# A change to a kernel

A Trainium2 kernel in raw Bass. Each change is traced through the code before it is run; then its result is given, and at the end why.

## The inputs

From the reference program:

~~~python
D_MODEL = 1024
BATCH = 1
SEQ = 256
DEPTH = 2
GRID_W = 64
CTX_LEN = 256
HEAD_DIM = 64
MIX_HEADS = D_MODEL // HEAD_DIM
A_Q_HEADS = MIX_HEADS // 2
A_KV_HEADS = A_Q_HEADS // 4
B_Q_HEADS = MIX_HEADS - A_Q_HEADS
B_KV_HEADS = B_Q_HEADS // 4
WINDOW = 128
BLOCK = 128
NA_ROWS = 8
NA_COLS = 16
NA_QCOLS = 16
NA_KCOLS = NA_QCOLS + NA_COLS
C_HEADS = D_MODEL // (2 * HEAD_DIM)
C_V_DIM = 2 * HEAD_DIM
D_FF = 4 * D_MODEL
ROPE_THETA = 10000.0
EPS = 1e-6
A_QW = A_Q_HEADS * HEAD_DIM
A_KVW = A_KV_HEADS * HEAD_DIM
B_QW = B_Q_HEADS * HEAD_DIM
B_KVW = B_KV_HEADS * HEAD_DIM
EVEN_WIDTHS = (A_QW, A_KVW, A_KVW, B_QW, B_KVW, B_KVW)
EVEN_IN = A_QW + 2 * A_KVW + B_QW + 2 * B_KVW
EVEN_OUT = A_QW + B_QW
C_QKW = C_HEADS * 2 * HEAD_DIM
C_VW = C_HEADS * C_V_DIM
ODD_IN = 2 * C_QKW + C_VW
A_HEADS = 6
A_NOPE = 64
A_ROPE = 32
A_V = 64
Q_LORA = 768
KV_LORA = 256
B_HEADS = 6
DILATED_PATTERNS = ((128, 1), (512, 4), (2048, 16))
C_HEADS_2 = 4
IDX_HEADS = 8
IDX_DIM = 64
def setup_inputs(seed=0):
    out = dict(first_inputs(seed))
    for name, value in second_inputs(seed + 1).items():
        if name != "x":
            out[name + "_2"] = value
    return out
def setup_inputs(seed=0):
    import zlib
    import numpy as np
    out = dict(_drawn_inputs(seed))
    spreads = {}
    factors = {'norm1_g': 5.11,
     'a_sink': 8.0,
     'b_rpb': 8.0,
     'lam_q1': 8.0,
     'lam_k1': 3.142,
     'lam_q2': 3.138,
     'subln_g': 6.192,
     'b_ada_2': 5.642,
     'q_norm_g_2': 8.0,
     'kv_norm_g_2': 8.0}
    for name, (base, spread) in spreads.items():
        noise = np.random.default_rng([zlib.crc32(name.encode()), seed]).standard_normal(out[name].shape)
        drawn = base * np.exp(spread * noise) if base else spread * noise
        out[name] = jnp.asarray(drawn.astype(out[name].dtype))
    for name, factor in factors.items():
        out[name] = (out[name] * factor).astype(out[name].dtype)
    return out
~~~

## The kernel

This version passes the check below. Parts that the changes do not touch are left out, as marked.

~~~python
import math
from contextlib import ExitStack
import concourse.bass as bass
import numpy as np
from concourse import mybir
F32 = mybir.dt.float32
F32R = mybir.dt.float32r
ALU = mybir.AluOpType
ACT = mybir.ActivationFunctionType
AX = mybir.AxisListType
P = 128
D = 1024
KT = D // P
N = 256
SLOTS = 4
# ... lines 16 to 22 stand in the diff
TAKEN = -3.0e38
TOPK = 64
LAM_INIT = 0.8 - 0.6 * math.exp(-0.3)
ALPHA = 4 ** 0.25
C_ID, C_ONE = 0, 128
C_COS, C_SIN, C_COSM, C_SINM = 256, 512, 768, 1024
C_WIN, C_CAU = 1280, 1792
C_END = 2176
# ... lines 31 to 37 left out
U_L0_MLP = U_L0_OUT + KT
MLP_UNITS = QUARTERS * 16
U_L1 = U_L0_MLP + MLP_UNITS
# ... lines 41 to 44 left out
B2_FM1 = 9
B2_FM2 = 14
B2_UNITS = B2_FM1 + B2_FM2 + 6 + KT + 5 + 1 + 1 + KT
UNITS = U_B2 + 2 * B2_UNITS
# ... lines 49 to 60 stand in the diff
AC_D, AC_S, AC_B, AC_END = 0, 8, 16, 32
LOADED = 3
def program(nc, wall, aall, const, prm, xin, rpb, ali, out):
    with ExitStack() as top:
# ... lines 65 to 67 left out
        def sem(name):
            if name not in sems:
                sems[name] = top.enter_context(nc.semaphore(name))
            return sems[name]
        ps = top.enter_context(nc.psum_tensor("ps", [P, 8, 512], F32))
        X = sb("X", [P, KT, 2 * N])
        raw = sb("raw", [P, SLOTS, 1024])
        whi = sb("whi", [P, SLOTS, 1024], F32R)
        wlo = sb("wlo", [P, SLOTS, 1024], F32R)
        wk1 = sb("wk1", [P, 4, 512])
        wk2 = sb("wk2", [P, 4, 512])
        RS = sb("RS", [P, 512])
        VR = sb("VR", [P, 2, 4])
        LS = sb("LS", [P, 3, 2])
        cst = sb("cst", [P, C_END])
        par = sb("par", [P, P_END])
        ada = sb("ada", [P, 3, 3 * 48])
# ... lines 85 to 91 left out
        ident = cst[:, C_ID:C_ID + P]
        ones = cst[:, C_ONE:C_ONE + P]
        E = wk1[:, :, :].rearrange("p (g r) n -> p g r n", g=2)
        PT = wk2[:, :, :].rearrange("p (g r) n -> p g r n", g=2)
        SQ = wk1
        Y = wk2[:, 0:2, :]
        RA = RS[:, :].rearrange("p (g n) -> p g n", g=2)
        OS = RS[:, :].rearrange("p (g n) -> p g n", g=4)
# ... lines 100 to 105 stand in the diff
        Hh = sb("Hh", [P, KT, 2 * N], F32R, b1)
        Hl = sb("Hl", [P, KT, 2 * N], F32R, b1)
        aring = sb("aring", [P, ADA_SLOTS, 1024], F32, b1)
        SB = sb("SB", [P, 3, 1024], F32, b1)
        AC = sb("AC", [P, AC_END], F32, b1)
        AR = sb("AR", [P, 2, P], F32, b1)
        pick = sb("pick", [P, 4], F32, b1)
        scs = sb("scs", [P, KT, 32], F32, b1)
# ... lines 114 to 143 left out
        AL = sb("AL", [P, 10, 384], F32, b2)
# ... lines 145 to 152 left out
        class Norm:
            def __init__(self, src, n, T, width, streams, dst, eps=1e-6, keep=None, ready=None,
                         direct=False):
# ... lines 156 to 159 left out
                self.ready = ready
                self.direct = direct
        def adacol(s, v, t):
            return ada[:, v, 48 * s + t:48 * s + t + 1]
        def xt(k, T):
            return X[:, k, 0:T]
# ... lines 166 to 168 left out
        Hdx = (lambda k: Hh[:, k, 0:N], lambda k: Hl[:, k, 0:N])
        Gd = (lambda k: Gh[:, k, :], lambda k: Gl[:, k, :])
        def counted(name, base):
# ... lines 172 to 178 stand in the diff
                            ready=counted("mlp_added", 25))
        norms["l1b"] = Norm(xt, 8, 256, D, [(0, *mod(6, 1, 0, 24))], Hdx, ready=counted("out_added", 8))
        norms["fin"] = Norm(xt, 8, 256, D, [(0, *mod(8, 2, 2, 0))], Gd, ready=counted("mlp_added", 57), keep=(14, None))
        for l in range(2):
            norms[f"q{l}"] = Norm(lambda k, T: PQ[:, k, 0:T], 6, 256, 768,
                                  [(0, lambda k, l=l: par[:, P_QN + 6 * l + k:P_QN + 6 * l + k + 1], None)],
                                  (lambda k: CQh[:, k, :], lambda k: CQl[:, k, :]),
                                  ready=lambda k: [])
            norms[f"kv{l}"] = Norm(lambda k, T: PQ[:, 6 + k, 0:T], 2, 256, 256,
                                   [(0, lambda k, l=l: par[:, P_KVN + 2 * l + k:P_KVN + 2 * l + k + 1], None)],
                                   (lambda k: CQh[:, 6 + k, :], lambda k: CQl[:, 6 + k, :]),
                                   ready=lambda k: [], direct=True)
            norms[f"ln{l}"] = Norm(xt, 8, 256, D, [(0, lambda k: SC[:, 9, k:k + 1], lambda k: SC[:, 13, k:k + 1])]
                                   if l == 0 else [], Gd if l == 0 else None, eps=1e-5,
                                   ready=counted("out_added", 16 + 8 * l), keep=(15, 16))
        order = ["l0a", "l0b", "l1a", "l1b", "fin", "q0", "kv0", "ln0", "q1", "kv1", "ln1"]
# ... lines 195 to 205 left out
        class Proj:
            outs = 0
            ropes = 0
            def __init__(self, u0, tiles):
# ... lines 210 to 212 left out
                Proj.ropes += sum(t.rope is not None for t in tiles)
            def rope_index(self, i):
                return self.r0 + sum(t.rope is not None for t in self.tiles[:i])
# ... lines 216 to 225 left out
        ROPE = {"q": (0, 128, C_COS, C_SIN), "m": (64, 128, C_COSM, C_SINM), "r": (0, 128, C_COSM, C_SINM),
# ... lines 227 to 300 left out
        J_L0 = (0, len(jobs))
# ... lines 302 to 310 left out
        for l in range(2):
            j0 = len(jobs)
            for i in range(3):
                jobs.append(Job(
# ... lines 315 to 318 left out
                    bias=two(cst[:, C_CAU:C_CAU + 384], 384),
                    v=(lambda p, kt, r, i=i: VA[:, kt, 64 * (2 * i + r):64 * (2 * i + r) + 64]),
                    dst=(Gh[:, i, :], Gl[:, i, :]), gate=GT[:, i, :]))
            for i in range(3):
                jobs.append(Job(
                    q=(lambda p, r, i=i: QZ[rows(r), i, P * p:P * p + P]),
                    k=(lambda p, r, i=i: KQ[rows(r), i, 0:KLEN[p]]), parts=KLEN,
                    bias=AL[:, 2 * i:2 * i + 2, :],
                    v=(lambda p, kt, r, i=i: V2[:, kt, N + 64 * (2 * i + r):N + 64 * (2 * i + r) + 64]),
                    dst=(Gh[:, 3 + i, :], Gl[:, 3 + i, :]), gate=GT[:, 3 + i, :]))
            for i in range(2):
                jobs.append(Job(
                    q=(lambda p, r, i=i: QZ[rows(r), 3 + i, P * p:P * p + P]),
                    k=(lambda p, r, i=i: KQ[rows(r), 3 + i, 0:KLEN[p]]), parts=KLEN,
                    bias=AL[:, 6 + 2 * i:8 + 2 * i, :],
                    v=(lambda p, kt, r, i=i: V2[:, kt, 640 * (1 - i) + 64 * r:640 * (1 - i) + 64 * r + 64]),
                    dst=(Gh[:, 6 + i, :], Gl[:, 6 + i, :]), gate=GT[:, 6 + i, :]))
            J_B2.append((j0, len(jobs)))
        GJOB = {g: n for n, g in enumerate(g for g in range(len(jobs)) if jobs[g].gate is not None)}
        HL = {}
        for g in range(len(jobs)):
            HL[g] = sum(1 for j in jobs[:g + 1] if not j.diff)
        block = top.enter_context(nc.Block())
        for l in range(2):
            norms[f"q{l}"].ready = lambda k, l=l: [("proj_out", p_a[l].o0 + 9), ("rope_out", p_a[l].r0 + 1)]
        @block.sync
        def _(sp):
            def weight(u, slot):
                if not isinstance(u, int) or u >= SLOTS:
                    sp.wait_ge(sem("w_lo"), u - (SLOTS - 1))
                src = wall[u] if isinstance(u, int) else wall[bass.ds(u, 1), :, :].rearrange("a p n -> p (a n)")
                sp.dma_start(raw[:, slot, :], src).then_inc(sem(f"w_landed{slot}"), 16)
            def ada_unit(a, slot):
                if not isinstance(a, int) or a >= ADA_SLOTS:
                    sp.wait_ge(sem("a_used"), a - (ADA_SLOTS - 1))
                src = aall[a] if isinstance(a, int) else aall[bass.ds(a, 1), :, :].rearrange("a p n -> p (a n)")
                sp.dma_start(aring[:, slot, :], src).then_inc(sem(f"a_landed{slot}"), 16)
            def mlp_loads(u0, ada=False):
                def quarter(it, steps):
# ... lines 358 to 364 stand in the diff
                    quarter(0, ADA_FIRST)
                with sp.Fori(1 if ada else 0, QUARTERS) as it:
                    quarter(it, ADA_STEPS if ada else ("",) * 16)
            sp.dma_start(par[:, :], prm).then_inc(sem("par_landed"), 16)
            sp.dma_start(cst[:, 0:C_COS], const[:, 0:C_COS]).then_inc(sem("cst_landed"), 16)
            for k in range(0, KT, 4):
                sp.dma_start(X[:, k:k + 4, :], xin[:, k:k + 4, :]).then_inc(sem(f"x_landed{k // 4}"), 16)
            for a in range(2):
                ada_unit(a, a)
            for u in range(FIRST):
# ... lines 375 to 386 stand in the diff
                for _ in range((ADA_L0[u - 6] if u >= 6 else 0) + (ADA_JOBS if u == 17 else 0)):
# ... lines 388 to 394 stand in the diff
            mlp_loads(U_L0_MLP + LOADED, ada=True)
            for u in range(U_L1 + LOADED, U_L1_MLP):
                weight(u, u % SLOTS)
            mlp_loads(U_L1_MLP)
            for u in range(U_B2, UNITS):
                weight(u, u % SLOTS)
                if u == U_B2 + 8:
                    sp.wait_ge(sem("mlp_added"), 65)
                if 0 <= u - (U_B2 + 8) < 10:
                    h = u - (U_B2 + 8)
                    sp.dma_start(AL[:, h, :], ali[:, h, :]).then_inc(sem("ali_landed"), 16)
                if u == U_B2 + B2_UNITS + 8:
                    sp.wait_ge(sem("m_done"), J_B2[0][1])
                if 0 <= u - (U_B2 + B2_UNITS + 8) < 4:
                    h = 6 + u - (U_B2 + B2_UNITS + 8)
                    sp.dma_start(AL[:, h, :], ali[:, h, :]).then_inc(sem("ali_landed"), 16)
            for k in range(0, KT, 2):
                sp.wait_ge(sem("finished"), k + 2)
                sp.dma_start(out[:, k:k + 2, :], X[:, k:k + 2, 0:N]).then_inc(sem("stored"), 16)
            sp.wait_ge(sem("stored"), 16 * KT // 2)
        @block.scalar
        def _(act):
            def split_hi(u, slot, lap):
                act.wait_ge(sem(f"w_landed{slot}"), 16 * lap)
                if not isinstance(u, int) or u >= SLOTS:
                    act.wait_ge(sem("w_used"), u - (SLOTS - 1))
                act.activation(whi[:, slot, :], raw[:, slot, :], ACT.Copy).then_inc(sem("w_hi"), 1)
            def ahead(u):
                if u + AHEAD < UNITS:
                    v = u + AHEAD
                    split_hi(v, v % SLOTS, v // SLOTS + 1)
            def ada_rows(k):
# ... lines 427 to 433 stand in the diff
                    ins = act.activation(n.dst[0](k)[:, c0:c0 + N], M[:, k % 2, c0:c0 + N], ACT.Identity, bias=shift(k))
                ins.then_inc(sem("nhi"), 1)
            def square(n, k):
                for name, value in n.ready(k):
                    act.wait_ge(sem(name), value)
                t = n.t0 + k
                if t >= 4:
                    act.wait_ge(sem("sq_used"), t - 3)
                act.activation(SQ[:, t % 4, 0:n.T], n.src(k, n.T), ACT.Square).then_inc(sem("sq"), 1)
            def squares(n):
                for k in range(n.n):
                    square(n, k)
            def his(n):
                for k in range(n.n):
                    act.wait_ge(sem("modded"), n.t0 + k + 1)
                    for c0, _, shift in n.streams:
                        c1 = min(c0 + N, n.T)
                        o, m = n.dst[0](k)[:, c0:c1], M[:, (n.t0 + k) % 2, c0:c1]
                        if shift is None:
                            ins = act.activation(o, m, ACT.Copy)
# ... lines 454 to 456 left out
            def evac(pr, i):
# ... lines 458 to 460 left out
                if t.rope is None:
                    act.activation(t.dst, bank[:, 0:t.T], ACT.Copy, scale=t.scale).then_inc(sem("proj_out"), 1)
                    return
                r = pr.rope_index(i)
                lo, hi, _, _ = ROPE[t.rope]
                if r >= 2:
                    act.wait_ge(sem("rope_out"), r - 1)
                ins = act.activation(wk1[lo:hi, r % 2, 0:N], bank[lo:hi, 0:N], ACT.Copy, scale=t.scale)
                if t.rest is not None:
                    rest = bank[0:64, 0:N] if t.rope == "m" else bank[:, N:2 * N]
                    ins = act.activation(t.rest, rest, ACT.Copy, scale=t.scale)
                ins.then_inc(sem("proj_out"), 1)
            def evac_v(u, o0, dsts):
                act.wait_ge(sem("w_used"), u + 1)
                for t, dst in enumerate(dsts):
                    src = v_place(o0, t) if dst.shape[1] == N else ps[:, (o0 + t) % 4, 0:dst.shape[1]]
                    act.activation(dst, src, ACT.Copy).then_inc(sem("proj_out"), 1)
# ... lines 478 to 491 left out
            def attend(j0, j1, begun=0):
                for s in range(j0, j1 + (7 if jobs[j0].diff else 6)):
# ... lines 494 to 507 left out
                    if j0 <= s - 4 < j1:
# ... lines 509 to 516 left out
                        else:
                            if g - 2 >= j0:
                                act.wait_ge(sem("o_m"), HL[g - 2])
                            n = N if jobs[g].tile is not None else P * jobs[g].np
                            act.activation(RA[:, g % 2, 0:n], ps[:, 6 + g % 2, N:N + n], ACT.Copy)\
                               .then_inc(sem("row_out"), 1)
                    if j0 <= s - 5 < j1 and not jobs[s - 5].diff:
                        g = s - 5
                        act.wait_ge(sem("o_m"), HL[g])
                        act.activation(jobs[g].dst[0], MO[:, g % 2, 0:P * jobs[g].np], ACT.Copy).then_inc(sem("o_hi"), 1)
                    if j0 + begun <= s < j1:
                        exps(s)
            def mlp(u0, h0, T, n):
                def quarter(it, last=None):
                    for j in range(16):
                        v = u0 + j + AHEAD
                        split_hi(16 * it + v, v % SLOTS, 4 * it + (v // SLOTS + 1))
                        if j < 8:
                            act.wait_ge(sem("w_used"), 16 * it + (u0 + j + 1))
                            act.wait_ge(sem("hid"), 8 * it + (h0 + j + 1))
                            act.activation(Y[:, j % 2, 0:T], ps[:, HID_BANKS[j % 4], 0:T], ACT.Relu).then_inc(sem("hid_r"), 1)
                            act.wait_ge(sem("hid_r"), 8 * it + (h0 + j + 1))
                            act.activation(HIDh[:, j, 0:T], Y[:, j % 2, 0:T], ACT.Square).then_inc(sem("hid_h"), 1)
                        elif last and j > 8:
# ... lines 541 to 543 left out
                with act.Fori(0, QUARTERS - 1) as it:
                    quarter(it)
# ... lines 546 to 550 left out
                        square(n, i - 1)
                square(n, KT - 1)
            act.wait_ge(sem("par_landed"), 16)
            act.activation(stp[:, 0, :, :], par[:, P_CV:P_CV + 24].rearrange("p (k v) -> p k v", v=3), ACT.Exp,
# ... lines 555 to 565 stand in the diff
                first_hi(norms["l0a"], k)
            for i in range(FIRST - 1):
                ahead(U_L0 + i + 1)
                evac(p_l0, i)
            evac(p_l0, FIRST - 1)
            for i in range(FIRST, L0_FM):
# ... lines 572 to 578 left out
            attend(*J_L0, begun=2)
            out_proj(U_L0_OUT, norms["l0b"])
            his(norms["l0b"])
            mlp(U_L0_MLP, 0, 512, norms["l1a"])
# ... lines 583 to 599 left out
            for l in range(2):
# ... lines 601 to 606 left out
                act.activation(KX[64:128, :], KK[0:64, :], ACT.Copy).then_inc(sem("ki_shift"), 1)
# ... lines 608 to 631 left out
                for i in range(KT):
# ... lines 633 to 637 left out
                    act.activation(GT[:, i, :], bank, ACT.Copy, scale=0.5).then_inc(sem("proj_out"), 1)
# ... lines 639 to 644 left out
                for i in range(3):
                    act.activation(KN[:, i, :], ps[:, (p_uk[l] + i) % 4, 0:N], ACT.Copy).then_inc(sem("proj_out"), 1)
                ahead(u0 + 43)
                evac_v(u0 + 43, V_UV[l], [VA[:, t, :] for t in range(2)])
                act.wait_ge(sem("sb_done"), l + 1)
# ... lines 650 to 659 left out
        def _(dve):
# ... lines 661 to 672 left out
            def ada_cols(k):
                dve.wait_ge(sem("ada_tr"), k + 1)
                dve.tensor_scalar(ada[:, 0:2, k], ps[:, 5, 0:2], par[:, P_AB + k:P_AB + k + 1], None, ALU.add)
                dve.tensor_scalar(SC[:, 0:2, k], ps[:, 5, 2:4], SC[:, 17, k:k + 1], par[:, P_N1 + k:P_N1 + k + 1],
                                  ALU.add, ALU.mult).then_inc(sem("ada_ready"), 1)
# ... lines 678 to 706 left out
            def ada_bias(lo, hi):
                for v in range(2):
                    ins = dve.tensor_tensor(ada[:, v, lo:hi], ada[:, v, lo:hi], par[:, P_AB + lo:P_AB + hi], ALU.add)
                link(ins)
            def ada_dots(it, j):
                first = isinstance(it, int)
                steps, lead = (ADA_FIRST, ADA_ROWS) if first else (ADA_STEPS, ADA_LEAD)
                before = "".join(steps[:j])
                for n, kind in enumerate(steps[j]):
                    p = len(before) + n
                    sofar = before + steps[j][:n]
                    seen = sofar.count(kind)
                    slot = (lead + p) % ADA_SLOTS
                    w = aring[:, slot, :]
                    dve.wait_ge(sem(f"a_landed{slot}"), 4 * ADA_TURN * it + 16 * ((lead + p) // ADA_SLOTS + 1))
                    if kind == "g":
                        c = 40 + seen
                        at = [(v, ada[:, v, c:c + 1], par[:, P_AB + c:P_AB + c + 1]) for v in range(2)]
                    else:
                        at = [(v, AC[:, c + seen:c + seen + 1], 0.0)
                              for v, c in {"d": [(0, AC_D), (1, AC_D + 4)], "s": [(0, AC_S)], "b": [(2, AC_B)]}[kind]]
                    for v, to, start in at:
                        ins = dve.tensor_tensor_reduce(ps[:, 6:8, :].rearrange("p b n -> p (b n)"), w, SB[:, v, :], 1.0,
                                                       start, ALU.mult, ALU.add, to)
                        if len(at) > 1 and v == 0:
                            ins.then_inc(sem("a_dots"), 1)
                            pairs = sofar.count("g") + sofar.count("d") + 1
                            dve.wait_ge(sem("a_dots"), 4 * it + ((0 if first else 8) + pairs))
                    ins.then_inc(sem("a_used"), 1)
                    dve.wait_ge(sem("a_used"), ADA_TURN * it + (lead + p + 1))
            def ada_sums(it):
# ... lines 738 to 743 left out
                dve.wait_ge(sem("ada_ready"), it + (ADA_GROUPS + 1))
# ... lines 745 to 750 left out
            def variance(n):
                dve.wait_ge(sem("sq_used"), n.t0 + n.n)
# ... lines 753 to 759 left out
            def deviation(n):
                dve.wait_ge(sem("sq_used"), n.t0 + n.n)
# ... lines 762 to 807 left out
            def rope(pr, i):
                t = pr.tiles[i]
                r = pr.rope_index(i)
                lo, hi, _, sines = ROPE[t.rope]
# ... lines 812 to 818 left out
                dve.tensor_tensor(t.dst, wk1[lo:hi, r % 2, N:2 * N], swapped, ALU.add).then_inc(sem("rope_out"), 1)
            def steps(pr, lo, hi):
# ... lines 821 to 850 left out
            def attend(j0, j1, begun=0):
                for s in range(j0, j1 + 4):
# ... lines 853 to 878 left out
                    if j0 <= s - 4 < j1 and jobs[s - 4].diff:
# ... lines 880 to 884 left out
                        dve.tensor_tensor_reduce(MO[:, g % 2, P:2 * P], o, o, 1.0, 0.0, ALU.mult,
                                                 ALU.add, small[:, g % 4, 13:14]).then_inc(sem("sub_sq"), 1)
                    if j0 <= s - 4 < j1 and not jobs[s - 4].diff:
# ... lines 888 to 890 left out
                        if j.gate is None:
                            dve.wait_ge(sem("row_out"), HL[g])
                        else:
                            dve.wait_ge(sem("row_gated"), GJOB[g] + 1)
                        if g - 2 >= j0:
                            dve.wait_ge(sem("o_lo"), HL[g - 2])
                            if jobs[g - 2].tile is not None:
                                ada_col(jobs[g - 2].tile, 6 + g % 2)
                        dve.tensor_tensor(MO[:, g % 2, 0:n], ps[:, 6 + g % 2, 0:n], RA[:, g % 2, 0:n], ALU.mult)\
                           .then_inc(sem("o_m"), 1)
            def index_heads(l, p):
# ... lines 902 to 904 left out
                for h in (2 * p, 2 * p + 1):
                    dve.wait_ge(sem("proj_out"), O_IX[l] + h + 1)
                    for t in range(2):
                        sl = slice(KOFF[t], KOFF[t] + KLEN[t])
                        base = IX[:, sl] if h else cst[:, C_CAU + KOFF[t]:C_CAU + KOFF[t] + KLEN[t]]
                        ins = dve.scalar_tensor_tensor(IX[:, sl], RI(h)[:, sl], WI[:, t, h:h + 1], base,
                                                       ALU.mult, ALU.add)
# ... lines 912 to 915 left out
            def topk_round(l, p):
# ... lines 917 to 923 left out
                if p == TOPK // 8 - 1:
                    dve.tensor_scalar(SEL, IX[:, :], -2.0e38, NEG, ALU.is_gt, ALU.mult).then_inc(sem("sel_done"), 1)
            def add_out(u0, o0, add, steps=None):
                for i in range(KT):
                    ahead(u0 + i)
                    if steps:
                        ada_tiles(steps + i)
                    dve.wait_ge(sem("w_used"), u0 + i + 1)
                    add(i, ps[:, i % 4, :]).then_inc(sem("out_added"), 1)
            def gated(s, t0, T):
                def add(i, bank):
                    for v in range(T // N):
                        x = X[:, i, N * v:N * v + N]
                        ins = dve.scalar_tensor_tensor(x, bank[:, N * v:N * v + N], adacol(s, v, t0 + i), x,
                                                       ALU.mult, ALU.add)
                    return ins
                return add
            def mlp(u0, h0, T, s, ada=False):
                def quarter(it):
                    def lo(j):
                        dve.wait_ge(sem("hid_h"), 8 * it + (h0 + j + 1))
                        dve.tensor_tensor(HIDl[:, j, 0:T], M[:, j % 2, 0:T], HIDh[:, j, 0:T].bitcast(F32),
                                          ALU.subtract).then_inc(sem("hid"), 1)
# ... lines 947 to 954 stand in the diff
                            dve.tensor_tensor(M[:, j % 2, 0:T], Y[:, j % 2, 0:T], Y[:, j % 2, 0:T], ALU.mult)\
                               .then_inc(sem("hid_a"), 1)
                            dve.wait_ge(sem("hid_a"), 8 * it + (h0 + j + 1))
                            lo(j)
                        else:
# ... lines 960 to 965 stand in the diff
                    quarter(0)
                with dve.Fori(1 if ada else 0, QUARTERS) as it:
                    quarter(it)
            dve.memset(scs[:, :, :], 0.0).then_inc(sem("dve_link"), 1)
# ... lines 970 to 975 left out
            link(dve.tensor_scalar(stp[:, 1, :, :], stp[:, 0, :, :], 1.0, None, ALU.add))
            link(dve.reciprocal(stp[:, 0, :, :], stp[:, 1, :, :]))
            dve.tensor_tensor(scs[:, :, 0:3], par[:, P_CV:P_CV + 24].rearrange("p (k v) -> p k v", v=3),
# ... lines 979 to 986 left out
            dve.tensor_scalar(SC[:, 17, :], par[:, P_AB + 8:P_AB + 16], 1.0, None, ALU.add)
            link(dve.tensor_scalar(SC[:, 16, :], par[:, P_LNB:P_LNB + 8], ALPHA, None, ALU.mult))
            dve.wait_ge(sem("lam_e"), 1)
            link(dve.tensor_tensor(lam[:, 4:5], lam[:, 3:4], lam[:, 2:3], ALU.subtract))
            link(dve.tensor_scalar(lam[:, 4:5], lam[:, 4:5], -LAM_INIT, None, ALU.add))
            dve.wait_ge(sem("cst_landed"), 16)
# ... lines 993 to 1002 stand in the diff
            dve.wait_ge(sem("spread"), 1)
            for k in range(KT):
                if k:
                    ada_cols(k)
                first_scaled(norms["l0a"], k)
                if k == 0:
                    split_lo(1, 1)
                first_lo(norms["l0a"], k)
                if k == 0:
# ... lines 1012 to 1018 stand in the diff
            ahead(U_L0 + L0_FM)
            ada_tiles(L0_FM)
            maxima(0)
            ahead(U_L0 + L0_FM + 1)
            ada_tiles(L0_FM + 1)
# ... lines 1024 to 1031 stand in the diff
            modulate(norms["l0b"])
            mlp(U_L0_MLP, 0, 512, 0, ada=True)
            dve.wait_ge(sem("ada_ready"), ADA_GROUPS + QUARTERS)
            scale_row(4, 1, 0, 8, P_N1 + 8)
# ... lines 1036 to 1039 left out
            steps(p_l1, 0, L1_FM)
# ... lines 1041 to 1052 left out
            link(dve.tensor_tensor(SC[:, 13, :], SC[:, 13, :], ada[:, 2, 120:128], ALU.add))
# ... lines 1054 to 1057 left out
            for l in range(2):
                u0 = U_B2 + l * B2_UNITS
                n = norms["ln0" if l else "fin"]
                for i in range(B2_FM1):
                    steps(p_a[l], i, i + 1)
                    if 3 <= i < 7:
                        kept(n, 2 * i - 6, 2 * i - 4)
                steps(p_b[l], 0, 4)
                variance(norms[f"q{l}"])
                steps(p_b[l], 4, 6)
                modulate(norms[f"q{l}"])
                steps(p_b[l], 6, 7)
                variance(norms[f"kv{l}"])
                steps(p_b[l], 7, 9)
                modulate(norms[f"kv{l}"])
                steps(p_b[l], 9, B2_FM2)
# ... lines 1074 to 1077 left out
                for i in range(KT):
                    ahead(u0 + 29 + i)
                    dve.wait_ge(sem("proj_out"), p_g[l].o0 + i + 1)
                    dve.scalar_tensor_tensor(GT[:, i, :], PQ[:, i, :], 1.0, GT[:, i, :], ALU.add, ALU.mult)
                    topk_round(l, i)
# ... lines 1083 to 1090 stand in the diff
                    x = X[:, i, 0:N]
                    return dve.scalar_tensor_tensor(x, bank[:, 0:N], SC[:, 10 + l, i:i + 1], x, ALU.mult, ALU.add)
                add_out(u0 + 44, 16 + 8 * l, add)
                dve.wait_ge(sem("mean_sum"), l + 1)
# ... lines 1095 to 1099 left out
        def _(pool):
            def root(dst, src, T):
                return pool.tensor_tensor(dst, src, mhalf[:, 0:1].to_broadcast([P, T]), ALU.pow)
            def inverse(n):
                pool.wait_ge(sem("var"), n.idx + 1)
                root(VR[:, 1, 0:n.T // P], VR[:, 0, 0:n.T // P], n.T // P).then_inc(sem("rstd"), 1)
            def roots(n):
                if not n.direct:
                    acc = RS[:, 0:n.T]
                    pool.wait_ge(sem("sq_used"), n.t0)
                    for k in range(1, n.n - 1):
                        t = n.t0 + k
                        pool.wait_ge(sem("sq"), t + 1)
                        prev = acc if k > 1 else SQ[:, n.t0 % 4, 0:n.T]
                        pool.tensor_tensor(acc, prev, SQ[:, t % 4, 0:n.T], ALU.add)\
                            .then_inc(sem("sq_used"), 2 if k == 1 else 1)
                        pool.wait_ge(sem("sq_used"), t + 1)
                inverse(n)
            def attend(j0, j1):
                for s in range(j0 + 1, j1 + 6):
                    if j0 <= s - 4 < j1 and jobs[s - 4].gate is not None:
                        g = s - 4
                        row = RA[:, g % 2, :]
                        pool.wait_ge(sem("row_out"), HL[g])
                        pool.tensor_tensor(row, row, jobs[g].gate, ALU.mult).then_inc(sem("row_gated"), 1)
                    if s - 1 < j1:
                        g = s - 1
                        n = 2 * jobs[g].np
                        pool.wait_ge(sem("rc_done"), HL[g])
                        if g - 2 >= j0:
                            pool.wait_ge(sem("pv_done"), g - 1)
                        pool.tensor_copy(RC[:, g % 2, 0:64 * n].rearrange("x (r n) -> x r n", n=64),
                                         small[:, g % 4, 8:8 + n][:, :, None].to_broadcast([P, n, 64]))\
                            .then_inc(sem("rc_wide"), 1)
                    if j0 <= s - 5 < j1:
                        g = s - 5
                        pool.wait_ge(sem("o_hi"), HL[g])
                        pool.tensor_tensor(jobs[g].dst[1], MO[:, g % 2, 0:P * jobs[g].np], jobs[g].dst[0].bitcast(F32),
                                           ALU.subtract).then_inc(sem("o_lo"), 1)
            def sub_roots(j0, j1):
                for g in range(j0, j1 + 2):
# ... lines 1141 to 1151 left out
                    pool.tensor_scalar(st[:, 14:15], st[:, 13:14], 1.0 / P, 1e-6, ALU.mult, ALU.add)\
# ... lines 1153 to 1158 left out
            def cosines(pr):
                for i, t in enumerate(pr.tiles):
                    if t.rope is None:
                        continue
                    r = pr.rope_index(i)
                    lo, hi, c, _ = ROPE[t.rope]
                    pool.wait_ge(sem("proj_out"), pr.o0 + i + 1)
                    if r >= 2:
                        pool.wait_ge(sem("rope_out"), r - 1)
# ... lines 1168 to 1174 stand in the diff
            roots(norms["l0b"])
            roots(norms["l1a"])
            cosines(p_l1)
            sub_roots(*J_L1)
            roots(norms["l1b"])
            roots(norms["fin"])
            for l in range(2):
                cosines(p_a[l])
# ... lines 1183 to 1192 stand in the diff
                for k in range(1, KT - 1):
                    pool.wait_ge(sem("out_added"), 16 + 8 * l + k + 1)
                    prev = RS[:, 0:N] if k > 1 else xt(0, N)
                    pool.tensor_tensor(RS[:, 0:N], prev, xt(k, N), ALU.add).then_inc(sem("tile_summed"), 1)
                    pool.wait_ge(sem("sq"), n.t0 + k + 1)
                    prev = RS[:, N:2 * N] if k > 1 else SQ[:, n.t0 % 4, 0:N]
                    pool.tensor_tensor(RS[:, N:2 * N], prev, SQ[:, (n.t0 + k) % 4, 0:N], ALU.add)\
                        .then_inc(sem("sq_used"), 2 if k == 1 else 1)
                    pool.wait_ge(sem("tile_summed"), 6 * l + k)
                    pool.wait_ge(sem("sq_used"), n.t0 + k + 1)
                inverse(n)
        @block.tensor
        def _(pe):
# ... lines 1206 to 1209 left out
            def wtile(slot, c0, n):
                return whi[:, slot, c0:c0 + n], wlo[:, slot, c0:c0 + n]
            def ada_mm(k):
# ... lines 1213 to 1224 stand in the diff
            def ada_tile(a, bank):
                u = ADA_EARLY + a
                pe.wait_ge(sem(f"a_landed{u % ADA_SLOTS}"), 16 * (u // ADA_SLOTS + 1))
                for i in range(2):
                    for j in range(4):
                        kt = 2 * j + i
                        ins = pe.matmul(ps[32 * j:32 * j + 32, bank, 3 * P:4 * P], scs[:, kt, :],
                                        aring[:, u % ADA_SLOTS, P * kt:P * kt + P], start=(i == 0), stop=(i == 1))
                ins.then_inc(sem("a_used"), 1)
            def ada_turn(k):
                pe.wait_ge(sem("ar_ready"), k + 1)
# ... lines 1236 to 1239 left out
                pe.matmul(ps[:, 5, 0:4], AR[:, k % 2, :], pick[:, :], start=True, stop=True).then_inc(sem("ada_tr"), 1)
            def sums(n):
                if n.idx:
                    pe.wait_ge(sem("modded"), n.t0)
                if n in (norms["q0"], norms["q1"]):
                    pe.wait_ge(sem("kept"), 8 if n is norms["q0"] else 16)
                def part(sq, first, last):
                    for t in range(n.T // P):
# ... lines 1248 to 1254 stand in the diff
                else:
                    pe.wait_ge(sem("sq_used"), n.t0 + n.n - 1)
                    part(RS, True, False)
                    pe.wait_ge(sem("sq"), n.t0 + n.n)
                    part(SQ[:, (n.t0 + n.n - 1) % 4, :], False, True).then_inc(sem("sq_used"), 1)
            def moments(n, l):
                def part(c, x, first, last):
                    for t in range(2):
                        ins = pe.matmul(ps[:, 7, c + 2 * t:c + 2 * t + 2], x[:, P * t:P * t + P], ones[:, 0:2],
                                        start=first and t == 0, stop=last and t == 1)
                    return ins
                pe.wait_ge(sem("tile_summed"), 6 * (l + 1))
                part(4, RS[:, 0:N], True, False)
                pe.matmul(ps[:, 6, 0:N], ones, RS[:, 0:N], start=True, stop=False)
                pe.wait_ge(sem("sq_used"), n.t0 + n.n - 1)
                part(0, RS[:, N:2 * N], False, False)
                pe.wait_ge(sem("out_added"), 24 + 8 * l)
                pe.matmul(ps[:, 6, 0:N], ones, xt(KT - 1, N), start=False, stop=True)
                part(4, xt(KT - 1, N), False, False).then_inc(sem("mean_sum"), 1)
                pe.wait_ge(sem("sq"), n.t0 + n.n)
                part(0, SQ[:, (n.t0 + n.n - 1) % 4, 0:N], False, True).then_inc(sem("sq_used"), 1)
            def spread(n):
                pe.wait_ge(sem("rstd"), n.idx + 1)
                for t in range(n.T // P):
                    ins = pe.transpose(ps[:, 7, P * t:P * t + P], VR[:, 1, t:t + 1].to_broadcast([P, P]), ident)
                ins.then_inc(sem("spread"), 1)
            def project(pr, lo, hi, x, kts=KT, ready=None):
                groups = [range(i, i + 1) for i in range(lo, hi)]
                if ready is not None:
                    groups = [range(0, TOGETHER)] + groups[TOGETHER:]
                for group in groups:
# ... lines 1286 to 1289 left out
                    for k in range(kts):
                        if group[0] == 0 and ready is not None:
                            pe.wait_ge(sem("nlo"), ready + k + 1)
# ... lines 1293 to 1298 left out
            def values(u, o0, toks, x, halves=(0, 1), free=None):
                paired = o0 == V_L0
                for half in halves:
                    pe.wait_ge(sem("w_lo"), u + half + 1)
                    for t in range(toks):
                        if half == 0:
                            pe.wait_ge(sem("proj_out"), o0 + t - 3 if free is None else free)
# ... lines 1306 to 1322 left out
            def attend(j0, j1, begun=0, values_out=0):
                for s in range(j0, j1 + 3):
# ... lines 1325 to 1328 left out
                    if j0 <= s - 2 < j1:
# ... lines 1330 to 1337 left out
                        if g > j0:
                            pe.wait_ge(sem("ev_a"), g)
                            if not j.diff:
                                pe.wait_ge(sem("ev_v"), HL[g - 1])
# ... lines 1342 to 1345 left out
                    if j0 <= s - 3 < j1:
                        g = s - 3
                        j = jobs[g]
                        if g - 2 >= j0:
                            if j.diff:
                                pe.wait_ge(sem("sub_o"), g - 2 - J_L1[0] + 1)
                            else:
                                pe.wait_ge(sem("o_m"), HL[g - 2])
# ... lines 1354 to 1358 left out
                        else:
                            if g - 2 >= j0 and jobs[g - 2].tile is not None:
                                pe.transpose(ps[:, 6 + g % 2, P:2 * P], RA[:, g % 2, P:2 * P], ident)
                            pe.wait_ge(sem("rc_wide"), HL[g])
# ... lines 1363 to 1367 left out
                            pe.wait_ge(sem("ev_v"), HL[g])
# ... lines 1369 to 1384 left out
            def project_out(u0, o0, T, x, ready, late={}):
                name, counts = ready
                for group in [range(0, TOGETHER)] + [range(i, i + 1) for i in range(TOGETHER, KT)]:
# ... lines 1388 to 1391 left out
                    for k in range(KT):
# ... lines 1393 to 1396 left out
                        for i in group:
                            ins = mm3(ps[:, i % 4, 0:T], wtile((u0 + i) % SLOTS, P * k, P),
# ... lines 1399 to 1401 left out
            def mlp(u0, h0, T, ready):
                with pe.Fori(0, QUARTERS) as it:
                    for group in [range(0, TOGETHER)] + [range(j, j + 1) for j in range(TOGETHER, 16)]:
                        for j in group:
                            pe.wait_ge(sem("w_lo"), 16 * it + (u0 + j + 1))
                            i = j - 8
                            if j in range(4, 8):
                                pe.wait_ge(sem("hid"), 8 * it + (2 + h0 + j - 3))
                            elif i >= 2:
                                pe.wait_ge(sem("mlp_added"), 8 * it + (1 + h0 + i - 1))
                            elif i >= 0:
                                pe.wait_ge(sem("mlp_added"), 8 * it + (1 + h0))
                        for k in range(KT):
                            if group[0] == 0:
                                pe.wait_ge(sem("nlo"), ready + k + 1)
                            if group[0] == 8:
                                pe.wait_ge(sem("hid"), 8 * it + (2 + h0 + k + 1))
                            for j in group:
                                b = ((Hh, Hl) if j < 8 else (HIDh, HIDl))
                                bank = HID_BANKS[j % 4] if j < 8 else 2 + j % 2
                                ins = mm3(ps[:, bank, 0:T], wtile((u0 + j) % SLOTS, P * k, P),
# ... lines 1423 to 1432 left out
            for v in range(3):
                if v == 2:
                    pe.wait_ge(sem("lam_e"), 1)
                for kt in range(KT):
# ... lines 1437 to 1447 stand in the diff
                for i in range(FIRST):
                    if k == 0:
                        pe.wait_ge(sem("w_lo"), U_L0 + i + 1)
# ... lines 1451 to 1454 left out
                    ins = mm3(ps[:, i, 0:2 * N], wtile((U_L0 + i) % SLOTS, P * k, P),
# ... lines 1456 to 1458 left out
            project(p_l0, FIRST, L0_FM, Hx)
# ... lines 1460 to 1465 left out
            pe.wait_ge(sem("a_used"), ADA_EARLY + ADA_PROJ)
            attend(*J_L0, begun=2, values_out=V_L0 + 4)
            project_out(U_L0_OUT, 0, 512, Hx, ("o_lo", [HL[3 * k + 2] for k in range(KT)]))
            sums(norms["l0b"])
            spread(norms["l0b"])
            mlp(U_L0_MLP, 0, 512, norms["l0b"].h0)
# ... lines 1472 to 1474 left out
            project(p_l1, 0, L1_FM, Hx, ready=norms["l1a"].h0)
# ... lines 1476 to 1643 left out
def kernel(**inputs):
# ... lines 1645 to 1647 left out
    const, ali = constants()
# ... lines 1649 to 1665 left out
~~~

## The check

Each version is built for the chip and then run in the instruction-level simulator with its race detector on. The run must end, and the outputs must be finite and agree with the reference within bounds. A version can fail by a data race, a semaphore race, a deadlock, NaN or inf, wrong values, a read of memory that it has not written, or a refusal by the build. The simulator fills memory that was never written with NaN and refuses most reads of bytes that still belong to an earlier tile.

## Change 1, to the kernel above

~~~diff
--- before.py
+++ after.py
@@ -16,7 +16,6 @@
 TOGETHER = 3
 AHEAD = 3
 ADA_SLOTS = 4
-ADA_BANKS = (6, 4)
 HID_BANKS = (0, 1, 4, 5)
 QUARTERS = 4
 NEG = -1.0e30
@@ -49,12 +48,12 @@
 ADA_GROUPS = KT
 FIRST = 4
 ADA_EARLY = 2 * KT
-ADA_L0 = (0, 0, 0, 0, 1, 2, 1, 1, 1, 1, 1, 0, 4, 1, 1, 1, 1, 0, 0, 0)
+ADA_L0 = (0, 0, 0, 0, 1, 1, 1, 1, 1, 1, 1, 0, 5, 0, 0, 1, 1, 1, 1, 0)
 ADA_PROJ = sum(ADA_L0[:12])
 ADA_JOBS = 8
 ADA_ROWS = ADA_EARLY + 24
-ADA_FIRST = ("g",) * 8 + ("ss", "d") * 4
-ADA_STEPS = ("ss", "d", "bb", "bb") * 4
+ADA_FIRST = ("g",) * 8 + ("ss", "sd", "d", "sd", "ss", "d", "ss", "")
+ADA_STEPS = ("ss", "d", "bb", "bb") * 2 + ("ss", "db", "bb", "db", "ss", "bb", "bb", "")
 ADA_TURN = len("".join(ADA_STEPS))
 ADA_LEAD = ADA_ROWS + len("".join(ADA_FIRST)) - ADA_TURN
 ADA_UNITS = ADA_LEAD + QUARTERS * ADA_TURN
@@ -100,6 +99,8 @@
         DS = RC[:, :, :].rearrange("p g (h n) -> p (g h) n", h=2)
         M = wk2[:, 2:4, :]
         SEL = wk2[:, 0, 0:384]
+        def first_square(k):
+            return (wk1 if k < 4 else wk2)[:, k % 4, :]
         def RI(h):
             return (wk2 if h < 4 else wk1)[:, h % 4, 0:384]
         b1 = ExitStack()
@@ -172,7 +173,7 @@
             return lambda k: [(name, base + k + 1)]
         norms = {}
         norms["l0a"] = Norm(xt, 8, 512, D, [(0, *mod(0, 0, 0, 0)), (N, *mod(1, 0, 1, 0))], Hd,
-                            ready=lambda k: [(f"x_landed{k // 4}", 16)], direct=True)
+                            ready=lambda k: [(f"x_landed{k // 4}", 16)])
         norms["l0b"] = Norm(xt, 8, 512, D, [(0, *mod(2, 0, 0, 24)), (N, *mod(3, 0, 1, 24))], Hd,
                             ready=counted("out_added", 0))
         norms["l1a"] = Norm(xt, 8, 512, D, [(0, *mod(4, 1, 0, 0)), (N, *mod(5, 1, 1, 0))], Hd,
@@ -358,7 +359,7 @@
                     a = ADA_LEAD if steps is ADA_STEPS else ADA_ROWS
                     for j in range(16):
                         weight(16 * it + (u0 + j), (u0 + j) % SLOTS)
-                        for _ in steps[j]:
+                        for _ in steps[j - 1]:
                             ada_unit(ADA_TURN * it + a, a % ADA_SLOTS)
                             a += 1
                 if ada:
@@ -375,12 +376,14 @@
                 weight(u, u)
             for a in range(2, ADA_EARLY):
                 ada_unit(a, a % ADA_SLOTS)
+                if a in (11, 13, 15):
+                    weight(a // 2 - 1, (a // 2 - 1) % SLOTS)
+                if a == 11:
+                    sp.dma_start(cst[:, C_COS:], const[:, C_COS:]).then_inc(sem("tables_landed"), 16)
             loaded = ADA_EARLY
-            for u in range(SLOTS, U_L0_MLP + LOADED):
+            for u in range(7, U_L0_MLP + LOADED):
                 weight(u, u % SLOTS)
-                if u == SLOTS:
-                    sp.dma_start(cst[:, C_COS:], const[:, C_COS:]).then_inc(sem("tables_landed"), 16)
-                if u == SLOTS + 1:
+                if u == 7:
                     for _ in range(ADA_SLOTS):
                         ada_unit(loaded, loaded % ADA_SLOTS)
                         loaded += 1
@@ -388,7 +391,7 @@
                     if loaded < ADA_ROWS:
                         ada_unit(loaded, loaded % ADA_SLOTS)
                         loaded += 1
-                if u == SLOTS + 2:
+                if u == 11:
                     for qr in range(4):
                         sp.dma_start(BI[64 * (qr % 2):64 * (qr % 2) + 64, qr // 2, :, :],
                                      rpb[:, :, 64 * (3 - qr):64 * (3 - qr) + N]).then_inc(sem("rpb_landed"), 16)
@@ -427,7 +430,7 @@
                 act.wait_ge(sem("a_used"), 2 * k + 2)
                 if k >= 2:
                     act.wait_ge(sem("ada_tr"), k - 1)
-                act.activation(AR[:, k % 2, :], ps[:, ADA_BANKS[k % 2], 0:P], ACT.Copy).then_inc(sem("ar_ready"), 1)
+                act.activation(AR[:, k % 2, :], ps[:, 6, 0:P], ACT.Copy).then_inc(sem("ar_ready"), 1)
             def first_hi(n, k):
                 for (c0, _, shift), name in zip(n.streams, ("mod_x", "modded")):
                     act.wait_ge(sem(name), k + 1)
@@ -555,11 +558,19 @@
                            scale=-1.0).then_inc(sem("silu_e"), 1)
             act.wait_ge(sem("lam_sum"), 1)
             act.activation(lam[:, 2:4], ps[:, 5, 0:2], ACT.Exp).then_inc(sem("lam_e"), 1)
-            squares(norms["l0a"])
-            ada_rows(0)
-            split_hi(0, 0, 1)
+            for k in range(KT):
+                act.wait_ge(sem(f"x_landed{k // 4}"), 16)
+                act.activation(first_square(k), X[:, k, :], ACT.Square).then_inc(sem("sq"), 1)
+            for v in (2, 1):
+                act.wait_ge(sem("sb_ps"), v + 1)
+                act.activation(SB[:, v, :], ps[:, 2 * v:2 * v + 2, :].rearrange("p b n -> p (b n)"), ACT.Copy)\
+                   .then_inc(sem("sb_rows"), 1)
+                if v == 2:
+                    ada_rows(0)
+            for u in range(2):
+                split_hi(u, u, 1)
             first_hi(norms["l0a"], 0)
-            for u in range(1, FIRST):
+            for u in range(2, FIRST):
                 split_hi(u, u, 1)
             for k in range(1, KT):
                 ada_rows(k)
@@ -947,8 +958,6 @@
                     for j in range(16):
                         v = u0 + j + AHEAD
                         split_lo(16 * it + v, v % SLOTS)
-                        if ada:
-                            ada_dots(it, j)
                         if j < 8:
                             dve.wait_ge(sem("hid_r"), 8 * it + (h0 + j + 1))
                             dve.wait_ge(sem("hid"), 8 * it + (h0 + j + 1))
@@ -960,6 +969,8 @@
                             i = j - 8
                             dve.wait_ge(sem("w_used"), 16 * it + (u0 + j + 1))
                             gated(s, 40, T)(i, ps[:, 2 + i % 2, :]).then_inc(sem("mlp_added"), 1)
+                        if ada:
+                            ada_dots(it, j)
                     if ada:
                         ada_sums(it)
                 if ada:
@@ -993,10 +1004,13 @@
             halves = ident.rearrange("p (s h r) -> p s h r", s=2, h=2)
             dve.tensor_tensor(pick[:, :].rearrange("p (s v) -> p s v", s=2), halves[:, :, 0, 0:2], halves[:, :, 1, 0:2],
                               ALU.add).then_inc(sem("pick_set"), 1)
-            for v in range(3):
-                dve.wait_ge(sem("sb_ps"), v + 1)
-                dve.tensor_copy(SB[:, v, :], ps[:, 2 * v:2 * v + 2, :].rearrange("p b n -> p (b n)"))\
-                   .then_inc(sem("sb_rows"), 1)
+            for k in range(1, KT):
+                dve.wait_ge(sem("sq"), k + 1)
+                dve.tensor_tensor(RS[:, :], RS[:, :] if k > 1 else first_square(0), first_square(k), ALU.add)\
+                   .then_inc(sem("sq_added"), 1)
+                dve.wait_ge(sem("sq_added"), k)
+            dve.wait_ge(sem("sb_ps"), 1)
+            dve.tensor_copy(SB[:, 0, :], ps[:, 0:2, :].rearrange("p b n -> p (b n)")).then_inc(sem("sb_row0"), 1)
             variance(norms["l0a"])
             ada_cols(0)
             split_lo(0, 0)
@@ -1012,7 +1026,8 @@
                     for u in range(2, FIRST):
                         split_lo(u, u)
             dve.wait_ge(sem("tables_landed"), 16)
-            dve.wait_ge(sem("sb_rows"), 3)
+            dve.wait_ge(sem("sb_rows"), 2)
+            dve.wait_ge(sem("sb_row0"), 1)
             for i in range(1, L0_FM):
                 steps(p_l0, i, i + 1)
                 ada_tiles(i)
@@ -1024,8 +1039,8 @@
             maxima(1)
             dve.wait_ge(sem("rpb_landed"), 16 * 4)
             attend(*J_L0, begun=2)
+            ada_bias(16 + ADA_PROJ, 16 + ADA_PROJ + ADA_JOBS)
             add_out(U_L0_OUT, 0, gated(0, 16, 512), 12)
-            ada_bias(16 + ADA_PROJ, 16 + ADA_PROJ + ADA_JOBS)
             scale_row(2, 0, 0, 32, P_N2)
             scale_row(3, 0, 1, 32, P_N2)
             variance(norms["l0b"])
@@ -1083,8 +1098,10 @@
                 steps(p_uq[l], 0, 5)
                 ahead(u0 + 42)
                 ahead(u0 + 43)
-                if l == 0:
-                    dve.wait_ge(sem("ali_landed"), 160)
+                dve.wait_ge(sem("ali_landed"), 16 * (10 + 4 * l))
+                dve.wait_ge(sem("sel_done"), l + 1)
+                dve.tensor_tensor(AL[:, 6:10, :], AL[:, 6:10, :], SEL[:, None, :].to_broadcast([P, 4, 384]), ALU.add)\
+                   .then_inc(sem("sb_done"), 1)
                 dve.wait_ge(sem("sb_done"), l + 1)
                 attend(*J_B2[l])
                 def add(i, bank, l=l):
@@ -1168,7 +1185,7 @@
                     pool.tensor_tensor(wk1[lo:hi, r % 2, N:2 * N], wk1[lo:hi, r % 2, 0:N], cst[lo:hi, c:c + N], ALU.mult)\
                         .then_inc(sem("rope_cos"), 1)
             pool.wait_ge(sem("mhalf_set"), 1)
-            roots(norms["l0a"])
+            inverse(norms["l0a"])
             pool.wait_ge(sem("tables_landed"), 16)
             cosines(p_l0)
             attend(*J_L0)
@@ -1183,10 +1200,6 @@
                 roots(norms[f"q{l}"])
                 roots(norms[f"kv{l}"])
                 pool.wait_ge(sem("rstd"), norms[f"kv{l}"].idx + 1)
-                pool.wait_ge(sem("sel_done"), l + 1)
-                pool.wait_ge(sem("ali_landed"), 16 * (10 + 4 * l))
-                pool.tensor_tensor(AL[:, 6:10, :], AL[:, 6:10, :], SEL[:, None, :].to_broadcast([P, 4, 384]), ALU.add)\
-                    .then_inc(sem("sb_done"), 1)
                 cosines(p_uq[l])
                 attend(*J_B2[l])
                 n = norms[f"ln{l}"]
@@ -1213,12 +1226,12 @@
                 for c in range(2):
                     a = 2 * k + c
                     pe.wait_ge(sem(f"a_landed{a % ADA_SLOTS}"), 16 * (a // ADA_SLOTS + 1))
-                    if c == 0 and k >= 2:
-                        pe.wait_ge(sem("ar_ready"), k - 1)
+                    if c == 0 and k:
+                        pe.wait_ge(sem("ar_ready"), k)
                     for i in range(2):
                         for j in range(4):
                             s, kt = j // 2, 2 * i + j % 2
-                            ins = pe.matmul(ps[32 * j:32 * j + 32, ADA_BANKS[k % 2], 0:P], scs[:, 4 * c + kt, :],
+                            ins = pe.matmul(ps[32 * j:32 * j + 32, 6, 0:P], scs[:, 4 * c + kt, :],
                                             aring[:, a % ADA_SLOTS, 2 * P * kt + P * s:2 * P * kt + P * s + P],
                                             start=(c == 0 and i == 0), stop=(c == 1 and i == 1))
                     ins.then_inc(sem("a_used"), 1)
@@ -1248,7 +1261,10 @@
                         ins = pe.matmul(ps[:, 7, 2 * t:2 * t + 2], sq[:, P * t:P * t + P], ones[:, 0:2],
                                         start=first and t == 0, stop=last and t == n.T // P - 1)
                     return ins
-                if n.direct:
+                if n is norms["l0a"]:
+                    pe.wait_ge(sem("sq_added"), KT - 1)
+                    part(RS, True, True).then_inc(sem("sq_used"), KT)
+                elif n.direct:
                     for k in range(n.n):
                         pe.wait_ge(sem("sq"), n.t0 + k + 1)
                         part(SQ[:, (n.t0 + k) % 4, :], k == 0, k == n.n - 1).then_inc(sem("sq_used"), 1)
@@ -1437,11 +1453,13 @@
                     ins = pe.matmul(ps[:, 2 * v + kt // 4, P * (kt % 4):P * (kt % 4) + P],
                                     scs[:, kt, v:v + 1].to_broadcast([P, P]), ident, start=True, stop=True)
                 ins.then_inc(sem("sb_ps"), 1)
+            ada_mm(0)
             sums(norms["l0a"])
-            pe.wait_ge(sem("sb_rows"), 3)
-            ada_mm(0)
+            pe.wait_ge(sem("sb_rows"), 1)
             ada_turn(0)
             spread(norms["l0a"])
+            pe.wait_ge(sem("sb_rows"), 2)
+            pe.wait_ge(sem("sb_row0"), 1)
             for k in range(KT):
                 if k + 1 < KT:
                     ada_mm(k + 1)
~~~

### Trace

1. The hunks in order.
 - Constants: `ADA_BANKS` goes. `ADA_L0`, `ADA_FIRST` and `ADA_STEPS` are redistributed.
 - `first_square(k)` names eight slots of wk1/wk2. l0a loses `direct`.
 - `mlp_loads` uses `steps[j - 1]`.
 - SP: weights 4 to 6 and the tables move into the early ada loop, four ada units move to u == 7, rpb to u == 11.
 - ACT: `ada_rows` reads bank 6. Squares go to eight slots. SB rows 2 and 1 are copied there.
 - DVE: dots come after the MLP work. It sums squares into RS and copies SB row 0. `ada_bias` precedes `add_out`. The AL + SEL addition arrives.
 - Pool: `inverse` only for l0a, and the AL addition is removed.
 - PE: `ada_mm` on bank 6 alone, `sums` from RS, new waits.

2. Counts. `ADA_L0[:12]` sums to 7 (was 8) and `ADA_L0[12:]` to 9, so 7 + 8 + 9 = 24 and `ADA_ROWS` = 40 still fits. Joined `ADA_FIRST` is 8 + 2+2+1+2+2+1+2+0 = 20 letters: 8 g, 8 s, 4 d. `ADA_STEPS` is 14 + 14 = 28: 8 s, 4 d, 16 b. These fill AC 8..15, 0..7 and 16..31 exactly. `ADA_LEAD` = 40 + 20 - 28 = 32. Turn 1 starts at unit 60, right after 40..59. Both tuples have 16 entries.

3. Does `steps[j - 1]` lose or misplace a unit? At j = 0 it takes `steps[-1]`, which is "" in both tuples. At j = 1 it loads entry 0 and at j = 15 entry 14. Nothing is lost. DVE at j needs units that SP issues after the weight of its j + 1, offset by LOADED = 3, call it U+j+4. That weight waits `w_lo` >= U+j+1, and DVE has already run `split_lo` of U+j+3. The units wait `a_used` up to a - 3. A step holds at most two units, so only earlier steps' units are awaited. No cycle.

4. `a_dots`: a first turn has 8 + 4 = 12 pairs, and later turns wait 4*it + 8 + pairs, which is 13 for the first pair at it = 1. Correct. The g columns 40..47 are produced at j = 0..7 and read by `gated` from j = 8, so moving dots behind the arithmetic is harmless. Dots write scratch banks 6, 7; hidden banks are 0, 1, 4, 5 and outputs 2, 3.

5. SP start. Weight 4 at a = 11 waits `w_lo` >= 1; weights 5 and 6 wait for 2 and 3. DVE makes `split_lo` 0, 1, 2, 3 in and around k = 0, using weights 0..3 loaded beforehand. Unit 11 waits `a_used` >= 8, four `ada_mm` calls. None of these needs weight 4: ACT's `ahead` comes after its k loop. Weight 7 onward continues the sequence, and a//2-1 gives 4, 5, 6 once each. Units 16..19 at u = 7 wait at most 16, all from `ada_mm`.

6. SP later. By u = 17 the total of tiles loaded is 4 + 7 + 8 = 19; the last waits for 15 used, which is 7 + 8, the end of the jobs. At u = 18 five more load, the last waiting for 20 used, which step 12's five tiles supply. The old version had 16 + 4 = 20 likewise. The lines choosing banks for a five-tile step are left out.

7. l0a squares. ACT writes wk1[0..3], wk2[0..3] and increments `sq` to 8. DVE at k = 1 waits `sq` >= 2 and adds slots 0, 1 into RS; at k = 4 it waits 5 and takes wk2[0]; at k = 7 it waits 8. Each addition is followed by `sq_added` >= k, closing the read of RS after its write. PE waits 7, reads RS, and adds KT = 8 to `sq_used`, the value `variance` waits for and l0b's `t0` expects. M in wk2[2:4] is written only by DVE after its sums completed.

8. SB and banks. PE fills banks 0..5. ACT copies v = 2 after `sb_ps` >= 3, then v = 1. DVE copies banks 0, 1 after `sb_ps` >= 1. Could `ada_turn(0)` hit bank 5 early? It waits `sb_rows` >= 1, whose first increment is the v = 2 copy. Meanwhile PE touches only banks 6 and 7. The first projection into banks 0..3 waits `sb_rows` 2 and `sb_row0` 1. The Trainium skill's PSUM page makes any two engines on one bank and quadrant a collision; the banks here are disjoint. DVE waits for both copies before dots read SB.

9. Single bank 6. `ada_mm(k)` waits `ar_ready` >= k, so rows 0..k-1 are copied. `ada_rows(k)` waits `a_used` >= 2k+2. `ada_mm(1)` meets `ar_ready` 1 from the copy before. Does the start deadlock? ACT's `ada_rows(0)` needs `ada_mm(0)`, now issued before `sums`, and `sums` needs DVE sums, which need only ACT squares issued earlier. It does not.

10. `ADA_PROJ` = 7 puts column 23 among the job tiles, and `gated` reads 16..23. `ada_bias(23, 31)` now precedes `add_out`, so column 23 has its bias. Columns 31..39 come from `ada_tiles(12..18)`. Is the removed link before `scale_row` missed? The last tile is now step 18, and the bodies of `ada_tiles` and `scale_row` are left out; nothing printed shows a missing wait.

11. AL addition. DVE waits `ali_landed` 160 or 224, which SP reaches with 10 and then 14 loads, and `sel_done` l+1. Both inputs are fp32 SBUF, legal for DVE. The second batch of four waits `m_done`, so 160 cannot be met by it. Does SEL, wk2[:, 0], survive until after `steps(p_uq[l], 0, 5)`? Printed rope writes go to wk1, `t.dst` and `t.rest`; the line forming `swapped` is left out. PT writes in attend follow DVE work behind `sb_done`. ACT waits `sb_done` only after `ahead(u0 + 43)` and the value evacuation, so DVE's preceding splits get their hi halves.

12. Pool no longer waits `sel_done` before `cosines(p_uq)`. Its wk1 writes wait `proj_out` from ACT, which writes the same slots first, so the RI readers must already be ordered before ACT.

13. Every changed count, bank and semaphore value closes on printed lines. The riskiest new access is SEL read after the uq ropes, supported by `sel_done` and by rope writes seen only in wk1, `t.dst` and `t.rest`. Next is `ada_turn(0)` on bank 5, closed by `pe.wait_ge(sem("sb_rows"), 1)`. The forecast is a pass, with residual doubt on the unseen tile-bank and rope lines.

Verdict before the run: it passes the check (chance of passing: 70 in 100).

### Result

The version failed with a data race.

~~~text
RaceCondition: Single-core race (core 0)
READ(ada) without proper synchronization with prior op WRITE(ada) which is DVE instruction #289, but this READ is only synchronized with DVE instructions through #287.
Prior Instruction I-4129 : DVE TensorReduce wait:S[o_lo]>=22 out=[dt.float32@ada_set+30:[[432, 128], [144, 2]]] in=[dt.float32@ps_set+3712:[[4096, 128], [1, 2], [32, 4]]] op=AluOpType.add axis=AxisListType.X 
Current Instruction I-4131 : DVE TensorTensor out=[dt.float32@ada_set+23:[[432, 128], [1, 8]]] in=[dt.float32@ada_set+23:[[432, 128], [1, 8]], dt.float32@par_set+47:[[269, 128], [1, 8]]] op=AluOpType.add 
~~~

## Trying a fix

DVE #289 (I-4129), the TensorReduce behind `o_lo` >= 22, writes `ada` column 30 in both streams. I-4131, the first addition of `ada_bias(23, 31)`, reads columns 23..30 but is synchronized only through #287. In DVE `attend`, `o_lo` 22 belongs to g = 23: `ada_col` handles job 21, then the multiplication increments `o_m`. The moved `ada_bias` follows with no completion wait; before, `add_out` stood between. The repair must wait for that final `o_m`, HL[23], keeping the new order needed by column 23. The move also took the `link` from between `add_out` and `scale_row`, while the last tile, column 39, now comes at step 18, i = 6. That read may have the same slip; waiting for the eighth `out_added` would cover it.

~~~diff
--- before.py
+++ after.py
@@ -1040,6 +1040,8 @@
             dve.wait_ge(sem("rpb_landed"), 16 * 4)
             attend(*J_L0, begun=2)
+            dve.wait_ge(sem("o_m"), HL[J_L0[1] - 1])
             ada_bias(16 + ADA_PROJ, 16 + ADA_PROJ + ADA_JOBS)
             add_out(U_L0_OUT, 0, gated(0, 16, 512), 12)
+            dve.wait_ge(sem("out_added"), KT)
             scale_row(2, 0, 0, 32, P_N2)
             scale_row(3, 0, 1, 32, P_N2)
~~~

The last `o_m` increment follows the column 30 reduction on DVE, so its wait orders both before the bias addition. The eighth `out_added` does the same for the late tiles before `scale_row`. Both counts come from DVE instructions already issued, so neither wait can deadlock, and no count changes. The remaining risk is a second fault in code the first run never reached: the moved dots on banks 6 and 7, or the AL addition. Chance of passing: 77 in 100.

The patched version passed the check.

The patched version passed, so the read of columns 23..30 is now ordered; it was not run on a chip. The `o_m` wait cures the reported race and keeps the new order. The `out_added` wait rests on a guess about the left-out `ada_tiles` and `scale_row`. It may only add order, holding `scale_row` until DVE's last output additions complete.

## Why change 1 failed

The rule, from the message, is that a DVE read of a DVE write needs an observed completion. Before the change `add_out` supplied it: its `w_used` wait follows `project_out`, which waits for `o_lo`; Pool raises that after ACT's `o_hi`, and ACT waits for `o_m`.

On a chip, harm is unlikely (not run). The Trainium skill's VectorE page says the DRAIN does not make a same-engine read-after-write safe, but that a semaphore or one intervening DVE op removed the stale reads it measured. The multiply stands between these two.

The trace in hindsight. Step 10 went wrong. It saw that "`ada_bias(23, 31)` now precedes `add_out`" and concluded "so column 23 has its bias". It checked which columns get a bias, never whether their last write had completed.

The printed `attend` answers that: in the last job's pass only the multiply after `ada_col` carries `.then_inc(sem("o_m"), 1)`, and no DVE wait comes between it and the moved call.

Step 10's question about a link before `scale_row` looked at the place the call left, not at the place it reached. Step 13's claim that every changed value closes was therefore too wide. The counts in steps 2 to 6 hold on recount, and the patched version changes none of them.

To carry over. When a DVE call moves up past a block of waits, find the last DVE write of each operand at its new place and the wait that shows DVE this write is complete; queue order alone does not satisfy this race detector.
